# A change to a kernel

A Trainium2 kernel in Tile. Each change is traced through the code before it is run; then its result is given, and at the end why.

## The inputs

From the reference program:

~~~python
D_MODEL = 1024
BATCH = 1
SEQ = 128
DEPTH = 1
DEC_BATCH = 1
DEC_SEQ = 1024
PAST_LEN = 128
GRID_W = 64
N_HEADS_A = 8
DK_A = 64
DV_A = 2 * DK_A
E_A = N_HEADS_A * DV_A
N_HEADS_R = 8
DK_R = 64
DV_R = 2 * DK_R
E_R = N_HEADS_R * DV_R
CHUNK = 128
Q_BLOCK = 128
ROPE_BASE = 10000.0
QA_W = N_HEADS_A * 2 * DK_A
KA_W = N_HEADS_A * 2 * DK_A
VA_W = E_A
ZA_W = E_A
QR_W = N_HEADS_R * DK_R
KR_W = N_HEADS_R * DK_R
VR_W = E_R
ZR_W = E_R
IN_W = QA_W + KA_W + VA_W + ZA_W + QR_W + KR_W + VR_W + ZR_W
IN_SPLITS = (QA_W, QA_W + KA_W, QA_W + KA_W + VA_W, QA_W + KA_W + VA_W + ZA_W,
             QA_W + KA_W + VA_W + ZA_W + QR_W, QA_W + KA_W + VA_W + ZA_W + QR_W + KR_W,
             QA_W + KA_W + VA_W + ZA_W + QR_W + KR_W + VR_W)
DEEPNORM_ALPHA = (2.0 * DEPTH) ** 0.25
DEEPNORM_BETA = (8.0 * DEPTH) ** -0.25
MOD_EPS = 1e-6
LN_EPS = 1e-5
kernel_name = "diff_retention_adaln_prefix_step"
F32 = jnp.float32
_first_inputs = setup_inputs
~~~

The reference program's inputs, by name, type and shape:

~~~text
x_prompt: float32 [1, 128, 1024]
x_sample: float32 [1, 1024, 1024]
cache_attn_k: float32 [1, 1, 128, 8, 128]
cache_attn_v: float32 [1, 1, 128, 8, 128]
state_ret_fwd: float32 [1, 1, 8, 64, 128]
state_ret_bwd: float32 [1, 1, 8, 64, 128]
c: float32 [1, 1024]
c_ctx: float32 [1024]
w_mod: float32 [1, 1024, 3072]
b_mod: float32 [1, 3072]
w_in: float32 [1, 1024, 7168]
lam_params: float32 [1, 4, 64]
subln_g: float32 [1, 128]
ret_decay: float32 [1, 2, 8]
ret_gn_g: float32 [1, 1024]
w_pa: float32 [1, 1024, 1024]
w_pr: float32 [1, 1024, 1024]
w_gate: float32 [1, 1024, 2048]
b_gate: float32 [1, 2048]
w_out: float32 [1, 1024, 1024]
ln_g: float32 [1, 1024]
ln_b: float32 [1, 1024]
~~~

## The kernel

This version passes the check below. Parts that the changes do not touch are left out, as marked.

~~~python
import heapq
import math
from contextlib import ExitStack
import numpy as np
import concourse.bass as bass
import concourse.tile as tile
from concourse import mybir
from concourse._compat import with_exitstack
F32 = mybir.dt.float32
F32R = mybir.dt.float32r
AF = mybir.ActivationFunctionType
ALU = mybir.AluOpType
AX = mybir.AxisListType
PSUM = bass.MemoryType.PSUM
P = 128
D = 1024
KT = D // P
NL = 1024
NT = NL + P
NTILE = NT // P
NH = 8
CW = 384
NC = NT // CW
GRID_W = 64
ROPE_BASE = 10000.0
LAM_INIT = 0.8 - 0.6 * math.exp(-0.3 * 0)
ALPHA = 2.0 ** 0.25
MOD_EPS = 1e-6
LN_EPS = 1e-5
SWAP = [i ^ 1 for i in range(32)]
class Sched:
    LAG = 0.15
    def __init__(self):
        self.t = 0.0
        self.e = {"act": 0.0, "dve": 0.0, "pool": 0.0}
        self.q = []
# ... lines 37 to 42 stand in the diff
        return self.e[eng] + self.LAG
    def later(self, at, fn, tag=None):
        h = [fn]
        heapq.heappush(self.q, (at, self.n, h))
        self.n += 1
        if tag is not None:
            self.pend.setdefault(tag, []).append(h)
# ... lines 50 to 53 left out
    def guard(self, tag, bufs):
        h = self.pend.get(tag, [])
        while len(h) >= bufs:
            self.call(h.pop(0))
# ... lines 58 to 60 left out
    def flush(self):
        while self.q:
            t, _, h = heapq.heappop(self.q)
# ... lines 64 to 66 left out
    def bank(self, tag):
        tok = [None]
        self.banks.setdefault(tag, []).append(tok)
        return tok
    def room(self, tag, bufs):
        h = self.banks.get(tag, [])
        if len(h) < bufs:
            return 0.0
# ... lines 75 to 93 stand in the diff
                assert nxt, "no stream can go on"
                self.t = max(self.t, min(nxt))
@with_exitstack
def hybrid_step(ctx: ExitStack, tc: tile.TileContext, I: dict, O: dict):
    nc = tc.nc
    sch = Sched()
    done = {}
# ... lines 101 to 107 left out
    def act(out, in_, func=AF.Copy, after=None, **kw):
        nc.scalar.activation(out, in_, func, **kw)
        extra = sum(not isinstance(v, (int, float)) for v in kw.values())
        return sch.op("act", 0.06 + out.free_size() / 1200 + 0.09 * extra, after)
    def v_tt(out, a, b, op, after=None):
        nc.vector.tensor_tensor(out, a, b, op=op)
        return sch.op("dve", 0.07 + out.free_size() / 960, after)
    def v_ts(out, a, s1, s2, op0, op1=None, after=None, fast=False):
        kw = {} if op1 is None else {"op1": op1}
        nc.vector.tensor_scalar(out, a, s1, s2, op0=op0, **kw)
        return sch.op("dve", 0.12 + out.free_size() / (1920 if fast else 960), after)
    def v_stt(out, a, s, b, op0, op1, after=None, **kw):
        nc.vector.scalar_tensor_tensor(out, a, s, b, op0=op0, op1=op1, **kw)
        return sch.op("dve", 0.12 + a.free_size() / 960, after)
    def v_recip(out, a, after=None):
        nc.vector.reciprocal(out, a)
        return sch.op("dve", 0.07 + out.free_size() * 0.00625, after)
    def v_bn(out, a, after=None):
        nc.vector.bn_stats(out, a)
        return sch.op("dve", 0.07 + a.free_size() / 960, after)
    def p_tt(out, a, b, op, after=None):
        nc.gpsimd.tensor_tensor(out, a, b, op=op)
        return sch.op("pool", 0.2 + out.free_size() * (0.17 if op == ALU.pow else 0.00205), after)
    def p_ts(out, a, s1, op0, after=None):
        nc.gpsimd.tensor_scalar(out, a, s1, None, op0=op0)
        return sch.op("pool", 0.2 + out.free_size() * 0.002, after)
    def hi_of(out, src, after=None):
        return act(out, src, after=after)
    def lo_of(eng, out, src, hi, after=None):
        return (v_tt if eng == "v" else p_tt)(out, src, hi.bitcast(F32), ALU.subtract, after)
    def rstd_of(out, var, eps, after=None):
        f = p_ts(out, var, eps, ALU.add, after)
        return p_tt(out, out, mhalf[:, 0:out.free_size()], ALU.pow, f)
    def dma(out, in_):
        nc.sync.dma_start(out=out, in_=in_)
    Kd = tc.dram_tile((NH, P, 2, 1280), F32, name="Kd")
    Qh = tc.dram_tile((NH, P, NT), F32, name="Qh")
    Ql = tc.dram_tile((NH, P, NT), F32, name="Ql")
# ... lines 146 to 157 stand in the diff
        PS[tag] = (pool, bufs)
        sch.banks.pop(tag, None)
    def room(tag):
        return sch.room(tag, PS[tag][1])
    def psum(tag, shape=(P, 512)):
        return PS[tag][0].tile(list(shape), F32, tag=tag, name=tag), sch.bank(tag)
# ... lines 164 to 167 left out
    psum_pool(ctx, "dn", 2)
    psum_pool(ctx, "tp", 2)
    Y = big.tile([P, 2, KT, NT], F32R, name="Y")
    ident = const.tile([P, P], F32, name="ident")
    ones = const.tile([P, P], F32, name="ones")
    mhalf = const.tile([P, 16], F32, name="mhalf")
    bg = const.tile([P, 16], F32, name="bg")
    bm = const.tile([P, 24], F32, name="bm")
# ... lines 176 to 200 stand in the diff
            self.gate, self.pool2, self.pre = gate, pool2, pre
            self.raw, self.hi, self.lo = [], [], []
            self.ready = 0.0
        def load(self):
            for s in self.srcs:
                r = wp.tile([P, 1024], F32, tag="raw", name="raw", bufs=3)
                dma(r, s)
                self.raw.append(r)
        def split(self):
            for i, r in enumerate(self.raw):
                pool = self.pool2 if i else wp
                h = pool.tile([P, 1024], F32R, tag="whi", name="whi")
                l = pool.tile([P, 1024], F32R, tag="wlo", name="wlo")
                f = hi_of(h, r)
                self.ready = lo_of("p", l, r, h, f)
                self.hi.append(h)
                self.lo.append(l)
# ... lines 218 to 224 left out
        def run(self):
            yield self.ready
            hi, lo = self.views()
            if self.kind == "W":
                for c in range(NC):
                    cs = slice(c * CW, (c + 1) * CW)
                    yield room("dn")
                    if self.pre is not None:
                        self.pre(c)
                    ps, tok = psum("dn")
                    for k in range(KT):
                        self.k_step(ps[:, :CW], hi, lo, k, cs)
                        if k % 2 == 1 and k < KT - 1:
                            yield 0
                    tok[0] = self.evac(c, ps[:, :CW])
                    yield 0
            else:
                for i in range(NTILE):
                    ts = slice(i * P, (i + 1) * P)
                    yield room("dn")
                    ps, tok = psum("dn")
                    for k in range(KT):
                        h, l = hi[k // 4][:, k % 4, :], lo[k // 4][:, k % 4, :]
                        r = self.rhs()
                        mm(ps[:, :256], r[:, 0, k, ts], h, k == 0, False)
                        mm(ps[:, :256], r[:, 0, k, ts], l, False, False)
                        mm(ps[:, :256], r[:, 1, k, ts], h, False, k == KT - 1)
                        if k % 4 == 3 and k < KT - 1:
# ... lines 253 to 267 stand in the diff
                after = nxt()
                if after is not None:
                    after.load()
            else:
                after = None
            if cur.gate is not None:
                yield cur.gate
            yield from cur.run()
            cur, ahead = ahead, after
        done[mark] = True
    def y_of():
        return Y
    def phase_h(first):
        es = ExitStack()
        p0 = es.enter_context(tc.tile_pool(name="p0", bufs=1, reuse_waits="tile"))
        with es:
# ... lines 284 to 317 stand in the diff
                for g in range(2):
# ... lines 319 to 333 stand in the diff
                        kk = g * 4 + k
                        tpose(tp[:, k * P:(k + 1) * P], xt[i][:, kk * P:(kk + 1) * P])
                    act(xnT[:, g * 4:(g + 1) * 4, i * P:(i + 1) * P],
                        tp.rearrange("p (k c) -> p k c", k=4))
# ... lines 338 to 351 stand in the diff
                for k in range(KT):
                    mm(ps[:, 0:2], wm[1, j][:, k, :], sc[:, k, :], k == 0, k == KT - 1)
# ... lines 354 to 370 stand in the diff
            for k in range(KT):
                if k + 1 < KT:
                    mod(k + 1)
                for n, j in enumerate(first):
                    for c in range(NC):
                        j.k_step(acc[n][c][:, :CW], *vw[n], k, slice(c * CW, (c + 1) * CW))
        return acc
    def phase_a():
        es_ps = ExitStack()
        psum_pool(es_ps, "a", 4)
        R = {}
        P_A = {}
        def r_job(nm, p):
            def evac(c, ps):
                if c == 0:
                    R[nm, p] = P_A["pa"].tile([P, NT], F32, tag=nm, name=nm)
                f = act(R[nm, p][:, c * CW:(c + 1) * CW], ps)
                if c == NC - 1:
                    done[nm, p] = f
# ... lines 390 to 395 stand in the diff
        pa = es.enter_context(tc.tile_pool(name="pa", bufs=1, reuse_waits="tile"))
        pw2 = es.enter_context(tc.tile_pool(name="pw2", bufs=1, reuse_waits="tile"))
        P_A["pa"] = pa
        for n, j in enumerate(first):
            for c in range(NC):
                j.evac(c, acc[n][c][:, :CW])
        rc = pa.tile([P, NL], F32, name="rc")
        rsn = pa.tile([P, NL], F32, name="rsn")
        lg = pa.tile([P, 32], F32, name="lg")
        DT = pa.tile([P, NH, P], F32, name="DT")
        RE = pa.tile([P, 2, P], F32, name="RE")
        kdec = pa.tile([P, 16], F32, name="kdec")
        g128 = pa.tile([P, NH], F32, name="g128")
        def decays():
            rd = I["ret_decay"]
            dec = pa.tile([P, 32], F32, name="dec")
            dma(dec[:, 0:16], rd.rearrange("d h -> (d h)").partition_broadcast(P))
            rp = rd.rearrange("d (q two) -> two d q", two=2)
            for r in range(2):
                dst = dec[r * 64:(r + 1) * 64, 16:24].rearrange("p (d q) -> p d q", d=2)
                dma(dst, rp[r].partition_broadcast(64))
# ... lines 417 to 427 stand in the diff
            yc = pa.tile([P, 32], F32, name="yc")
            v_ts(yc, y, 0.5, None, ALU.min)
            v_ts(s, yc, -1.0, 2.0, ALU.mult, ALU.add)
            v_recip(s, s)
            v_tt(s, s, yc, ALU.mult)
            v_tt(s2, s, s, ALU.mult)
            nc.vector.memset(acc, 1.0 / 15)
            for n in (13, 11, 9, 7, 5, 3, 1):
                v_tt(acc, acc, s2, ALU.mult)
                v_ts(acc, acc, 1.0 / n, None, ALU.add)
            v_stt(lg, acc, -2.0, s, ALU.mult, ALU.mult)
            big_y = pa.tile([P, 32], mybir.dt.uint32, name="big_y")
# ... lines 440 to 456 stand in the diff
        def k_parts(dst, hb, lb):
            for m in range(2):
# ... lines 459 to 481 stand in the diff
            def evac(c, ps):
                n = min(CW, NL - c * CW)
                cs = slice(c * CW, c * CW + n)
                sch.guard("rt", 1 if c == 0 else 2)
                if c == 0:
# ... lines 487 to 493 stand in the diff
                f2 = v_tt(rt[:, :n], ps[:, :n], rc[:, cs], ALU.mult)
                if n < CW:
                    f2 = max(f2, act(rt[:, n:], ps[:, n:]))
                    if k:
                        dma(O["nk"][h], rt[:, n:])
                f3 = p_tt(sw[:, :n], sw[:, :n], rsn[:, cs], ALU.mult, f1)
                f3 = p_tt(rt[:, :n], rt[:, :n], sw[:, :n], ALU.add, max(f2, f3))
                def fin():
# ... lines 502 to 508 left out
                    if c == NC - 1:
                        hb, lb = hh.bitcast(F32), ll.bitcast(F32)
                        if k:
                            k_parts(lambda r, m: Kd[h, r, m, P:], hb, lb)
                        else:
                            dma(Qh[h], hb)
                            dma(Ql[h], lb)
                sch.later(f3, fin, "rt")
                return f2
# ... lines 518 to 525 stand in the diff
                if i == NTILE - 1:
                    nv = pa.tile([P, 256], F32, tag="nv", name="nv")
                    f = max(f, act(nv, ps))
                    dma(O["nv"][:, p * 256:(p + 1) * 256], nv)
                vd = Vd.rearrange("h p s i d -> p s i h d")
                dma(vd[:, 0, 1 + i, 2 * p:2 * p + 2], hh.bitcast(F32))
                dma(vd[:, 1, 1 + i, 2 * p:2 * p + 2], ll.bitcast(F32))
                return f
            return Job("V", [I["w_va"][p, 0], I["w_va"][p, 1]], y_of, evac, pool2=pw2)
        def vr_job(p):
            def evac(i, ps):
                if i == 0:
                    R["vr", p] = pa.tile([P, NTILE, 256], F32, tag="vr", name="vr")
                f = act(R["vr", p][:, i, :], ps)
                if i == NTILE - 1:
# ... lines 541 to 559 stand in the diff
                    rt_f = act(RT[:, d, :], RE[:, d, :], AF.Exp, scale=lg[:, 16 + d * 4 + p:17 + d * 4 + p])
                KD = [pa.tile([P, NTILE, 2, 64], F32, tag=f"KD{e}", name="KD") for e in range(2)]
                for g0, gn in GR:
                    yield room("tp")
                    tp, tok = psum("tp", (P, 4, P))
                    for i in range(gn):
                        tpose(tp[:, i, :], kr[:, (g0 + i) * P:(g0 + i + 1) * P])
# ... lines 567 to 572 left out
                for e in range(2):
# ... lines 574 to 576 left out
                    QD = pa.tile([P, NL], F32, tag="QD", name="QD")
# ... lines 578 to 582 left out
                    SS = pa.tile([P, NCH, P], F32, tag="SS", name="SS")
# ... lines 584 to 612 left out
                    def outp(g0, gn, t, _):
# ... lines 614 to 621 left out
                        for i in range(gn):
                            v_bn(stt[:, g0 + i, :], ops[:, i, :])
                            nc.vector.bn_aggr(mv[:, g0 + i, :], stt[:, g0 + i:g0 + i + 1, :])
                            f2 = sch.op("dve", 0.08)
                        tok[0] = max(f, f2)
                        return f2
                    todo = []
# ... lines 629 to 637 left out
                    f = outp(*todo.pop(0))
                    rstd = pa.tile([P, NTILE], F32, tag="rstd", name="rstd")
                    f = rstd_of(rstd, mv[:, :, 1], LN_EPS, f)
                    normed = [None]
                    def norm():
                        for c in range(NTILE):
                            normed[0] = v_ts(osb[:, c, :], osb[:, c, :], mv[:, c, 0:1], rstd[:, c:c + 1],
# ... lines 645 to 651 stand in the diff
                        for i in range(gn):
# ... lines 653 to 682 stand in the diff
            dma(dst[1, h, :, cs], ll.bitcast(F32))
            if c == NC - 1:
                done["gate_out", h, dst is OAd] = True
# ... lines 686 to 697 stand in the diff
        def load_k(h):
            t = pb.tile([P, 2, 1280], F32R, tag="K", name="K", bufs=2)
            dma(t.bitcast(F32), Kd[h])
            Kt[h] = t
        def load_v(h):
            t = pb.tile([P, 2, 10, P], F32R, tag="V", name="V", bufs=1)
            dma(t.bitcast(F32), Vd[h])
            Vt[h] = t
        def load_q(h, c):
            n = 256 if c < 4 else P
            cs = slice(c * 256, c * 256 + n)
            a = pb.tile([P, 2, 256], F32R, tag="QH", name="QH", bufs=2)
            b = pb.tile([P, 256], F32R, tag="QL", name="QL", bufs=2)
            src = Qh[h].rearrange("(m p) t -> p m t", m=2)
            for r in range(2):
                dma(a[r * 64:(r + 1) * 64, :, :n].bitcast(F32), src[:, :, cs])
            dma(b[:, :n].bitcast(F32), Ql[h, :, cs])
            Qt[h, c] = (a, b)
# ... lines 716 to 721 stand in the diff
                if c == 1 and h + 1 < NH:
                    load_k(h + 1)
                K = Kt[h]
                QH, QL = Qt[h, c]
# ... lines 726 to 735 stand in the diff
                        yield room("S")
                        S, tok = psum("S", (P, 3, 512))
                        if lat:
                            mr = slice(m * 64, m * 64 + 64)
                            for b in range(3):
                                mm(S[:, b, :CW], QH[:, m, qs], K[:, m, b * CW:(b + 1) * CW], True, False)
# ... lines 742 to 745 left out
                            f = act(E[m].rearrange("p (b k) -> p b k", b=3), S[:, :, :CW], AF.Exp, after=f,
                                    bias=nm[:, m:m + 1], accum_out=s[:, m:m + 1])
                        else:
# ... lines 749 to 754 left out
                            for m in range(2):
                                f = act(E[m][:, :P], S[:, m, :P], AF.Exp, after=f, bias=nm[:, m:m + 1],
                                        accum_out=s[:, m:m + 1])
# ... lines 758 to 767 left out
        def pv_stream():
            used = 0
            for h in range(NH):
                yield lambda: 0.0 if h < 2 or ("gate_out", h - 2, True) in done else None
                sch.guard("head", 1)
                o_sb = pz.tile([P, NT], F32, tag="o_sb", name="o_sb", bufs=2)
                rec = pb.tile([P, NT], F32, tag="rec", name="rec")
                V = Vt[h]
                for c in range(5):
# ... lines 777 to 820 left out
                    cs = slice(c * 256, c * 256 + n)
# ... lines 822 to 830 left out
                def head(h=h, o_sb=o_sb, rec=rec):
                    act(rec, rec, AF.Sqrt)
                    f = sch.op("act", 2.6)
                    OS[h] = o_sb
                    done["attn", h] = v_stt(o_sb, o_sb, subg, rec, ALU.mult, ALU.mult, f)
                sch.later(rec_f, head, "head")
            yield lambda: done.get(("attn", NH - 1))
# ... lines 838 to 845 stand in the diff
                f = act(t, ps, AF.Tanh, scale=0.5, bias=bg[:, j:j + 1])
                dma(Gd[j, :, c * CW:(c + 1) * CW], t)
                return f
            return Job("W", [I["w_gate"][j]], y_of, evac)
        D_ = {}
        def load_big(dst, src):
            for k in range(KT):
                for s in range(2):
                    dma(dst[:, s, k, :].bitcast(F32), src[s, k])
        def pa_job(j):
            t = {}
            def pre(c):
                if j == 0 and c == 0:
                    load_big(Y, ORd)
                t[c] = pz.tile([P, CW], F32, tag="gt", name="gt", bufs=2)
                dma(t[c], Gd[j, :, c * CW:(c + 1) * CW])
            def evac(c, ps):
                f = v_stt(t[c], t[c], 1.0, ps, ALU.add, ALU.mult)
                dma(Td[j, :, c * CW:(c + 1) * CW], t[c])
                return f
            return Job("W", [I["w_pa"][j]], lambda: D_["X"], evac, pre=pre)
        def w_out_load(n):
            r = wp.tile([P, 1024], F32, tag="raw", name="raw", bufs=3)
            dma(r, I["w_out"][n // 4, n % 4])
            D_["wo", n] = r
        def w_out_split(n):
# ... lines 872 to 875 left out
            f = hi_of(hs, r3)
            lo_of("v" if n % 2 else "p", ls, r3, hs, f)
        def pr_job(j):
            t = {}
            def pre(c):
                tr = pz.tile([P, CW], F32, tag="gt", name="gt", bufs=2)
                tm = pz.tile([P, CW], F32, tag="tz", name="tz", bufs=2)
# ... lines 883 to 890 stand in the diff
                tr, tm = t[c]
                f = v_stt(tr, tr, 1.0, ps, ALU.add, ALU.mult)
                v_tt(tr, tr, tm, ALU.add)
# ... lines 894 to 912 stand in the diff
            if gates:
                return g_job(gates.pop(0))
            if pas:
                return pa_job(pas.pop(0))
# ... lines 917 to 926 stand in the diff
        pd = es_d.enter_context(tc.tile_pool(name="pd", bufs=1, reuse_waits="tile"))
        X = D_["X"] = pd.tile([P, 2, KT, NT], F32R, name="X")
        psum_pool(es_d, "e", 4)
        def x_loads():
            for k in range(KT):
                yield lambda: 0.0 if ("gate_out", k, True) in done else None
                for s in range(2):
                    dma(X[:, s, k, :].bitcast(F32), OAd[s, k])
        def ada_gate():
            yield lambda: 0.0 if ("gate_out", NH - 1, True) in done else None
            yield sch.t + 5.0
            scb = [pz.tile([P, NT], F32, tag="o_sb", name="o_sb", bufs=2) for _ in range(2)]
            junk = pd.tile([P, D], F32, tag="gl", name="junk", bufs=1)
# ... lines 940 to 957 left out
            tp, tok = psum("tp")
            tpose(tp[0:16, :P], gc.rearrange("p r j -> p (r j)"))
            gt = pd.tile([16, P], F32, name="gtr")
            tok[0] = act(gt, tp[0:16, :P])
            dma(gated, gt)
            gl = D_["gl"] = pd.tile([P, D], F32, tag="gl", name="gl", bufs=1)
            dma(gl, gated[0:8].rearrange("t d -> (t d)").partition_broadcast(P))
            for nm in ("ln_g", "ln_b"):
                t = D_[nm] = pz.tile([P, NT], F32, tag="o_sb", name="o_sb", bufs=2)
# ... lines 967 to 973 stand in the diff
        lng, lnb = D_["ln_g"][:, :D], D_["ln_b"][:, :D]
        def out_stream():
            for i in range(NTILE):
                ts = slice(i * P, (i + 1) * P)
                sch.guard("y", 2)
                y = pd.tile([P, D], F32, tag="y", name="y", bufs=2)
                xt = wp.tile([P, 1024], F32, tag="raw", name="raw", bufs=3)
# ... lines 981 to 983 left out
                    gl = wp.tile([P, 1024], F32, tag="raw", name="raw", bufs=3)
# ... lines 985 to 999 left out
                mv = pd.tile([P, 2], F32, tag="mv", name="mv", bufs=2)
                nc.vector.bn_aggr(mv, st)
                rs = pd.tile([P, 1], F32, tag="rs", name="rs", bufs=2)
                f = rstd_of(rs, mv[:, 1:2], LN_EPS, f + 0.1)
                def fin(i=i, y=y, mv=mv, rs=rs):
                    for g in range(2):
                        gs = slice(g * 512, (g + 1) * 512)
                        v_stt(y[:, gs], y[:, gs], mv[:, 0:1], lng[:, gs], ALU.subtract, ALU.mult)
                        v_stt(y[:, gs], y[:, gs], rs, lnb[:, gs], ALU.mult, ALU.add)
                        dma(O["y"][i, :, gs], y[:, gs])
                sch.later(f, fin, "y")
            done["E"] = True
# ... lines 1012 to 1021 stand in the diff
    inv = (f(ROPE_BASE) ** (-np.arange(n_freq, dtype=f) / f(n_freq))).astype(f)
    n = np.arange(NL)
    ang = np.concatenate([(n // GRID_W).astype(f)[:, None] * inv, (n % GRID_W).astype(f)[:, None] * inv], axis=-1)
    cos, sin = np.cos(ang).astype(f), np.sin(ang).astype(f)
# ... lines 1026 to 1053 left out
    for nm, n in names:
# ... lines 1055 to 1059 left out
    wm = a["w_mod"][0]
# ... lines 1061 to 1110 left out
~~~

## The check

Each version is built for the chip and then run in the instruction-level simulator with its race detector on. The run must end, and the outputs must be finite and agree with the reference within bounds. A version can fail by a data race, a semaphore race, a deadlock, NaN or inf, wrong values, a read of memory that it has not written, or a refusal by the build. The simulator fills memory that was never written with NaN and refuses most reads of bytes that still belong to an earlier tile. Tile gives a tile its slot at its first write; tiles of one tag take their slots in the order in which the code first writes them, while other ready work may be reordered; a deadlock over slots is found when the kernel is built.

## Change 1, to the kernel above

~~~diff
--- before.py
+++ after.py
@@ -37,6 +37,7 @@
         self.n = 0
         self.banks = {}
         self.pend = {}
+        self.ready = {}
     def op(self, eng, cost, after=None):
         s = max(self.e[eng], self.t + self.LAG if after is None else after)
         self.e[eng] = s + cost
@@ -75,19 +76,20 @@
         tok = h[-bufs]
         return lambda: tok[0]
     def run(self, streams, until):
-        live = [[s, 0.0] for s in streams]
+        live = list(streams)
         while not until():
             self.due()
             nxt = [self.q[0][0]] if self.q else []
-            for e in live:
-                r = e[1]() if callable(e[1]) else e[1]
+            for g in live:
+                r = self.ready.get(g, 0.0)
+                r = r() if callable(r) else r
                 if r is None:
                     continue
                 if r <= self.t:
                     try:
-                        e[1] = next(e[0])
+                        self.ready[g] = next(g)
                     except StopIteration:
-                        live.remove(e)
+                        live.remove(g)
                     break
                 nxt.append(r)
             else:
@@ -146,12 +148,14 @@
     Vd = tc.dram_tile((NH, P, 2, 10, P), F32, name="Vd")
     OAd = tc.dram_tile((2, NH, P, NT), F32, name="OAd")
     ORd = tc.dram_tile((2, NH, P, NT), F32, name="ORd")
+    ONd = tc.dram_tile((NH, P, NT), F32, name="ONd")
     Gd = tc.dram_tile((16, P, NT), F32, name="Gd")
     Td = tc.dram_tile((8, P, NT), F32, name="Td")
     gated = tc.dram_tile((16, P), F32, name="gated")
     const = ctx.enter_context(tc.tile_pool(name="const", bufs=1))
     big = ctx.enter_context(tc.tile_pool(name="big", bufs=1))
     wp = ctx.enter_context(tc.tile_pool(name="wp", bufs=2))
+    pz = ctx.enter_context(tc.tile_pool(name="pz", bufs=1))
     PS = {}
     def psum_pool(es, tag, bufs):
         pool = es.enter_context(tc.tile_pool(name="ps_" + tag, bufs=bufs, space=PSUM, reuse_waits="tile"))
@@ -176,25 +180,6 @@
     subg = const.tile([P, 1], F32, name="subg")
     gng = const.tile([P, NH], F32, name="gng")
     lam = const.tile([P, 1], F32, name="lam")
-    def load_consts():
-        nc.gpsimd.memset(ones, 1.0 / P)
-        nc.gpsimd.memset(mhalf, -0.5)
-        dma(bg, I["b_gate"])
-        dma(subg, I["subln_g"])
-        dma(gng, I["ret_gn_g"])
-        p_ts(bg, bg, 0.5, ALU.mult)
-        p_ts(subg, subg, (1.0 - LAM_INIT) * 0.25, ALU.mult)
-        p_ts(gng, gng, 0.25, ALU.mult)
-    def load_lam(pool):
-        lp = pool.tile([P, 4, 64], F32, name="lp")
-        dma(lp, I["lam_params"].partition_broadcast(P))
-        pr = pool.tile([P, 2, 64], F32, name="lpr")
-        v_tt(pr, lp[:, 0:4:2, :], lp[:, 1:4:2, :], ALU.mult)
-        sm = pool.tile([P, 2], F32, name="lsm")
-        nc.vector.tensor_reduce(sm, pr, axis=AX.X, op=ALU.add)
-        act(sm, sm, AF.Exp)
-        v_tt(lam, sm[:, 0:1], sm[:, 1:2], ALU.subtract)
-        v_ts(lam, lam, LAM_INIT, None, ALU.add)
     class Job:
         def __init__(self, kind, srcs, rhs, evac, gate=None, pool2=None, pre=None):
             self.kind, self.srcs, self.rhs, self.evac = kind, srcs, rhs, evac
@@ -253,15 +238,12 @@
                             yield 0
                     tok[0] = self.evac(i, ps[:, :256])
                     yield 0
-    def dense(nxt, mark, first=None):
+    def dense(nxt, mark):
         cur = nxt()
-        if first is None:
-            cur.load()
+        cur.load()
         ahead = nxt()
-        if ahead is not None:
-            ahead.load()
-        if first is None:
-            cur.split()
+        ahead.load()
+        cur.split()
         while cur is not None:
             if ahead is not None:
                 ahead.split()
@@ -284,34 +266,30 @@
             xnT = p0.tile([P, KT, NT], F32, name="xnT")
             cond = p0.tile([P, KT, 2], F32, name="cond")
             sc = p0.tile([P, KT, 2], F32, name="sc")
-            scb = p0.tile([P, 2, D], F32, name="scb")
             sh = p0.tile([P, KT, 2], F32, name="sh")
             xt = []
+            def p0x(name):
+                return p0.tile([P, D], F32, tag="xt", name=name, bufs=6)
             def load_x(i):
-                t = p0.tile([P, D], F32, tag="xt", name="xt", bufs=6)
+                t = p0x("xt")
                 dma(t, I["x"][i])
                 xt.append(t)
             load_x(0)
             dma(ident, I["ident"])
             dma(cond, I["cond"])
-            dma(scb, I["cond_rows"].partition_broadcast(P))
-            dma(bm, I["b_mod"])
             for i in range(1, 6):
                 load_x(i)
-            load_consts()
+            nc.gpsimd.memset(ones, 1.0 / P)
+            nc.gpsimd.memset(mhalf, -0.5)
             wm = {}
             def load_wm(j):
                 for kind, nm in ((1, "w_scale"), (0, "w_shift")):
-                    t = p0.tile([P, KT, P], F32, tag="wm", name="wm", bufs=6)
+                    t = p0.tile([P, KT, P], F32, tag="wm", name="wm", bufs=5)
                     dma(t, I[nm][j] if kind else I[nm][j].rearrange("p (k c) -> p k c", c=P))
                     wm[kind, j] = t
             act(sc, cond, AF.Tanh, scale=0.5)
             v_stt(sc, sc, 1.0, cond, ALU.add, ALU.mult)
             v_ts(sc, sc, 0.5, None, ALU.mult)
-            for r in range(2):
-                th = p0.tile([P, NT], F32, tag="hf", name="hf", bufs=2)
-                act(th[:, :D], scb[:, r, :], AF.Tanh, scale=0.5)
-                v_stt(scb[:, r, :], th[:, :D], 1.0, scb[:, r, :], ALU.add, ALU.mult)
             nrm = {}
             def stats(i):
                 st = p0.tile([P, 2, 6], F32, tag="st", name="st", bufs=2)
@@ -319,15 +297,20 @@
                     v_bn(st[:, g, :], xt[i][:, g * 512:(g + 1) * 512])
                 mv = p0.tile([P, 2], F32, tag="mv", name="mv", bufs=3)
                 nc.vector.bn_aggr(mv, st)
-                rs = p0.tile([P, 1], F32, tag="rs", name="rs", bufs=3)
-                rstd_of(rs, mv[:, 1:2], MOD_EPS)
+                rs = p0.tile([P, 2], F32, tag="rs", name="rs", bufs=3)
+                rstd_of(rs[:, 0:1], mv[:, 1:2], MOD_EPS)
                 nrm[i] = (mv, rs)
+            scb = []
             stats(0)
             for i in range(NTILE):
                 if i + 1 < NTILE:
                     stats(i + 1)
                 mv, rs = nrm.pop(i)
-                v_ts(xt[i], xt[i], mv[:, 0:1], rs, ALU.subtract, ALU.mult, fast=True)
+                if i % 2:
+                    v_stt(rs[:, 1:2], mv[:, 0:1], -1.0, rs[:, 0:1], ALU.mult, ALU.mult)
+                    act(xt[i], xt[i], AF.Identity, scale=rs[:, 0:1], bias=rs[:, 1:2])
+                else:
+                    v_ts(xt[i], xt[i], mv[:, 0:1], rs[:, 0:1], ALU.subtract, ALU.mult, fast=True)
                 for g in range(2):
                     tp = psum_now("tp")
                     for k in range(4):
@@ -338,14 +321,22 @@
                 if i + 6 < NTILE:
                     load_x(i + 6)
                 if i == 2:
+                    dma(bm, I["b_mod"])
                     load_wm(0)
                     first[0].load()
                     load_wm(1)
                     first[1].load()
-                    load_wm(2)
-                    load_lam(p0)
+                if i in (2, 3):
+                    t = p0x("scb")
+                    dma(t, I["cond_rows"][i - 2].partition_broadcast(P))
+                    scb.append(t)
+                if i == 5:
+                    first[0].split()
                 if i == 6:
-                    first[0].split()
+                    for r in range(2):
+                        th = pz.tile([P, NT], F32, tag="o_sb", name="th", bufs=2)
+                        act(th[:, :D], scb[r], AF.Tanh, scale=0.5)
+                        v_stt(scb[r], th[:, :D], 1.0, scb[r], ALU.add, ALU.mult)
             first[1].split()
             def mod(j):
                 ps = psum_now("tp")
@@ -354,17 +345,16 @@
                 m1 = p0.tile([P, 2], F32, tag="mod", name="mod", bufs=2)
                 w = wm[0, j].rearrange("p k c -> p (k c)")
                 for r in range(2):
-                    junk = p0.tile([P, D], F32, tag="xt", name="junk", bufs=6)
-                    v_stt(junk, w, 0.5, scb[:, r, :], ALU.mult, ALU.mult, accum_out=sh[:, j, r:r + 1])
+                    v_stt(p0x("junk"), w, 0.5, scb[r], ALU.mult, ALU.mult, accum_out=sh[:, j, r:r + 1])
                 v_ts(m1, ps[:, 0:2], bm[:, 8 + j:9 + j], 1.0, ALU.add, ALU.add)
                 v_ts(sh[:, j, :], sh[:, j, :], bm[:, j:j + 1], None, ALU.add)
-                if j + 3 < KT:
-                    load_wm(j + 3)
-                hf = p0.tile([P, NT], F32, tag="hf", name="hf", bufs=2)
+                if j + 2 < KT:
+                    load_wm(j + 2)
+                hf = pz.tile([P, NT], F32, tag="o_sb", name="hf", bufs=2)
                 for r, (a, b) in enumerate(((0, NL), (NL, NT))):
                     v_ts(hf[:, a:b], xnT[:, j, a:b], m1[:, r:r + 1], sh[:, j, r:r + 1], ALU.mult, ALU.add, fast=True)
                 hi_of(Y[:, 0, j, :], hf)
-                lo_of("v", Y[:, 1, j, :], hf, Y[:, 0, j, :])
+                lo_of("p", Y[:, 1, j, :], hf, Y[:, 0, j, :])
             acc = [[psum_now("dn" if n == 0 and c < 2 else "a") for c in range(NC)] for n in range(2)]
             vw = [j.views() for j in first]
             mod(0)
@@ -390,6 +380,13 @@
                 return f
             return Job("W", [I["w_" + nm][p]], y_of, evac,
                        gate=lambda: 0.0 if p == 0 or ("core", 2 * p - 1) in done else None)
+        def load_small():
+            dma(bg, I["b_gate"])
+            dma(subg, I["subln_g"])
+            dma(gng, I["ret_gn_g"])
+            p_ts(bg, bg, 0.5, ALU.mult)
+            p_ts(subg, subg, (1.0 - LAM_INIT) * 0.25, ALU.mult)
+            p_ts(gng, gng, 0.25, ALU.mult)
         first = [r_job("qr", 0), r_job("kr", 0)]
         acc = phase_h(first)
         es = ExitStack()
@@ -417,11 +414,23 @@
                 dma(dec[r * 64:(r + 1) * 64, 24:32], rd[r].partition_broadcast(64))
             kx = pa.tile([P, 16], F32, name="kx")
             dma(kx, I["ret_kexp"])
+            lp = pa.tile([P, 4, 64], F32, name="lp")
+            dma(lp, I["lam_params"].partition_broadcast(P))
             dma(RE, I["ret_const"][:, 4:6])
             cst = pa.tile([P, 4, P], F32, tag="inn", name="cst", bufs=2)
             dma(cst, I["ret_const"][:, 0:4])
+            yield sch.t + 6.0
+            load_small()
+            lpr = pa.tile([P, 2, 64], F32, name="lpr")
+            v_tt(lpr, lp[:, 0:4:2, :], lp[:, 1:4:2, :], ALU.mult)
+            sm = pa.tile([P, 2], F32, name="lsm")
+            nc.vector.tensor_reduce(sm, lpr, axis=AX.X, op=ALU.add)
+            yield sch.op("dve", 0.2)
+            act(sm, sm, AF.Exp)
             y = pa.tile([P, 32], F32, name="y")
-            act(y, dec, AF.Exp, scale=math.log(2.0))
+            yield act(y, dec, AF.Exp, scale=math.log(2.0))
+            v_tt(lam, sm[:, 0:1], sm[:, 1:2], ALU.subtract)
+            v_ts(lam, lam, LAM_INIT, None, ALU.add)
             s = pa.tile([P, 32], F32, name="s")
             s2 = pa.tile([P, 32], F32, name="s2")
             acc = pa.tile([P, 32], F32, name="acc")
@@ -440,17 +449,18 @@
             v_ts(big_y, y, 0.5, None, ALU.is_gt)
             ln = pa.tile([P, 32], F32, name="ln")
             v_ts(ln, y, -1.0, 1.0, ALU.mult, ALU.add)
-            act(ln, ln, AF.Ln)
+            yield sch.e["dve"]
+            yield act(ln, ln, AF.Ln) + 2.6
             nc.vector.copy_predicated(lg, big_y, ln)
-            v_tt(kdec, kx, lg[:, 0:16], ALU.mult)
-            act(kdec, kdec, AF.Exp)
+            yield v_tt(kdec, kx, lg[:, 0:16], ALU.mult)
+            yield act(kdec, kdec, AF.Exp) + 1.3
             v_ts(kdec, kdec, 0.125, None, ALU.mult)
             act(g128, lg[:, 24:32], AF.Exp, scale=float(P))
             for h in range(NH):
-                ef = pa.tile([P, CW], F32, tag="sw", name="ef", bufs=2)
+                ef = pz.tile([P, CW], F32, tag="tz", name="ef", bufs=2)
                 eb = pa.tile([P, CW], F32, tag="rt", name="eb", bufs=2)
                 act(ef[:, :P], cst[:, 0, :], AF.Exp, scale=lg[:, h:h + 1])
-                act(eb[:, :P], cst[:, 1, :], AF.Exp, scale=lg[:, 8 + h:9 + h])
+                yield act(eb[:, :P], cst[:, 1, :], AF.Exp, scale=lg[:, 8 + h:9 + h])
                 v_tt(ef[:, :P], ef[:, :P], cst[:, 2, :], ALU.mult)
                 v_tt(eb[:, :P], eb[:, :P], cst[:, 3, :], ALU.mult)
                 v_tt(DT[:, h, :], ef[:, :P], eb[:, :P], ALU.add)
@@ -459,23 +469,29 @@
                 r, o = slice(m * 64, m * 64 + 64), slice(64 - m * 64, 128 - m * 64)
                 dma(dst(r, m), hb[r])
                 dma(dst(o, m), lb[r])
-        def cache(nm):
-            sch.guard("rt", 1)
-            t = wp.tile([P, 1024], F32, tag="raw", name="raw", bufs=3)
-            dma(t, I[nm].rearrange("p h c -> p (h c)"))
-            hh = pa.tile([P, NT], F32R, tag="qkh", name="qkh")
-            ll = pa.tile([P, NT], F32R, tag="qkl", name="qkl")
-            hi_of(hh[:, :1024], t)
-            lo_of("v", ll[:, :1024], t, hh[:, :1024])
-            hb = hh.bitcast(F32)[:, :1024].rearrange("p (h c) -> p h c", h=NH)
-            lb = ll.bitcast(F32)[:, :1024].rearrange("p (h c) -> p h c", h=NH)
-            if nm == "ck":
-                kd = Kd.rearrange("h p m c -> p m h c")
-                k_parts(lambda r, m: kd[r, m, :, 0:P], hb, lb)
-            else:
-                vd = Vd.rearrange("h p s i d -> p s i h d")
-                dma(vd[:, 0, 0], hb)
-                dma(vd[:, 1, 0], lb)
+        def cache():
+            ts = {}
+            for n, nm in enumerate(("ck", "cv")):
+                ts[nm] = pa.tile([P, NTILE * P], F32, tag=f"KD{n}", name="cache")
+                dma(ts[nm][:, :NH * P], I[nm].rearrange("p h c -> p (h c)"))
+            yield sch.t + 8.0
+            for nm in ("ck", "cv"):
+                t = ts[nm][:, :NH * P]
+                hh = pa.tile([P, NL], F32, tag="QD", name="ch")
+                ll = pa.tile([P, NL], F32, tag="SS", name="cl")
+                f = hi_of(hh.bitcast(F32R), t)
+                yield f
+                f = p_tt(ll.bitcast(F32R), t, hh, ALU.subtract, f)
+                hb = hh.rearrange("p (h c) -> p h c", h=NH)
+                lb = ll.rearrange("p (h c) -> p h c", h=NH)
+                if nm == "ck":
+                    kd = Kd.rearrange("h p m c -> p m h c")
+                    k_parts(lambda r, m: kd[r, m, :, 0:P], hb, lb)
+                else:
+                    vd = Vd.rearrange("h p s i d -> p s i h d")
+                    dma(vd[:, 0, 0], hb)
+                    dma(vd[:, 1, 0], lb)
+                yield f + 3.0
         def qk_job(kind, h):
             k = kind == "k"
             st = {}
@@ -487,7 +503,7 @@
                     st["h"] = pa.tile([P, NT], F32R, tag="qkh", name="qkh")
                     st["l"] = pa.tile([P, NT], F32R, tag="qkl", name="qkl")
                 hh, ll = st["h"], st["l"]
-                sw = pa.tile([P, CW], F32, tag="sw", name="sw", bufs=2)
+                sw = pz.tile([P, CW], F32, tag="tz", name="sw", bufs=2)
                 rt = pa.tile([P, CW], F32, tag="rt", name="rt", bufs=2)
                 nc.vector.stream_shuffle(sw[:, :n], ps[:, :n], SWAP)
                 f1 = sch.op("dve", 0.07 + n / 960)
@@ -518,8 +534,8 @@
             return Job("W", [I["w_ka" if k else "w_qa"][h]], y_of, evac)
         def v_job(p):
             def evac(i, ps):
-                hh = pa.tile([P, 2, P], F32R, tag="vh", name="vh", bufs=3)
-                ll = pa.tile([P, 2, P], F32R, tag="vl", name="vl", bufs=3)
+                hh = pz.tile([P, CW], F32R, tag="goh", name="vh", bufs=2)[:, :256].rearrange("p (h d) -> p h d", h=2)
+                ll = pz.tile([P, CW], F32R, tag="gol", name="vl", bufs=2)[:, :256].rearrange("p (h d) -> p h d", h=2)
                 p2 = ps.rearrange("p (h d) -> p h d", h=2)
                 f = hi_of(hh, p2)
                 f = lo_of("v", ll, p2, hh, f)
@@ -541,19 +557,13 @@
                     done["vr", p] = f
                 return f
             return Job("V", [I["w_vr"][p, 0], I["w_vr"][p, 1]], y_of, evac, pool2=pw2)
-        def zr_job(h):
-            def evac(c, ps):
-                return gate_out(pa, c, ps, R["on", h], ORd, h, 1)
-            return Job("W", [I["w_zr"][h]], y_of, evac, gate=lambda: done.get(("core", h)))
         GR = ((0, 4), (4, 4), (8, 1))
         NCH = NL // P
         def core():
-            decays()
+            yield from decays()
+            yield from cache()
             for p in range(4):
                 yield lambda: done.get(("vr", p))
-                if p == 1:
-                    cache("ck")
-                    cache("cv")
                 qr, kr, vr = R["qr", p], R["kr", p], R["vr", p]
                 RT = pa.tile([P, 2, P], F32, tag="RT", name="RT")
                 for d in range(2):
@@ -645,7 +655,7 @@
                                              ALU.subtract, ALU.mult, fast=True)
                     sch.later(f, norm)
                     yield lambda: normed[0]
-                    on = R["on", h] = pa.tile([P, NT], F32, tag="on", name="on", bufs=2)
+                    on = pz.tile([P, NT], F32, tag="o_sb", name="on", bufs=2)
                     for g0, gn in GR:
                         yield room("tp")
                         tp, tok = psum("tp", (P, 4, P))
@@ -653,30 +663,38 @@
                             tpose(tp[:, i, :], osb[:, g0 + i, :])
                         tok[0] = act(on[:, g0 * P:(g0 + gn) * P].rearrange("p (c i) -> p c i", i=P), tp[:, :gn],
                                      scale=gng[:, h:h + 1])
+                    dma(ONd[h], on)
                     done["core", h] = tok[0]
         jobs = []
         for p in range(4):
             if p:
                 jobs += [r_job("qr", p), r_job("kr", p)]
             jobs += [vr_job(p), qk_job("k", 2 * p), qk_job("q", 2 * p), qk_job("k", 2 * p + 1), v_job(p),
-                     qk_job("q", 2 * p + 1), zr_job(2 * p), zr_job(2 * p + 1)]
-        it = iter(jobs)
+                     qk_job("q", 2 * p + 1)]
+        last = jobs[-1].evac
+        def last_evac(c, ps):
+            f = last(c, ps)
+            if c == NC - 1:
+                done["A"] = True
+            return f
+        jobs[-1].evac = last_evac
+        todo.extend(jobs)
         dma(rc, I["rope_c"])
         dma(rsn, I["rope_s"])
-        sch.run([core(), dense(lambda: next(it, None), "A")], lambda: "A" in done)
+        sch.run([core(), stream], lambda: "A" in done and ("core", NH - 1) in done)
         sch.flush()
         es.close()
         es_ps.close()
-    def gate_out(pool, c, ps, o, dst, h, gb):
+    def gate_out(c, ps, o, dst, h):
         cs = slice(c * CW, (c + 1) * CW)
         sch.guard("tz", 2)
-        tz = pool.tile([P, CW], F32, tag="tz", name="tz", bufs=2)
+        tz = pz.tile([P, CW], F32, tag="tz", name="tz", bufs=2)
         f = act(tz, ps, AF.Tanh, scale=0.5)
         f2 = v_stt(tz, tz, 1.0, ps, ALU.add, ALU.mult, f)
-        f3 = p_tt(tz, tz, o[:, cs], ALU.mult, f2)
+        f3 = p_tt(tz, tz, o, ALU.mult, f2)
         def fin():
-            hh = pool.tile([P, CW], F32R, tag="goh", name="goh", bufs=gb)
-            ll = pool.tile([P, CW], F32R, tag="gol", name="gol", bufs=gb)
+            hh = pz.tile([P, CW], F32R, tag="goh", name="goh", bufs=2)
+            ll = pz.tile([P, CW], F32R, tag="gol", name="gol", bufs=2)
             f = hi_of(hh, tz)
             lo_of("p", ll, tz, hh, f)
             dma(dst[0, h, :, cs], hh.bitcast(F32))
@@ -686,12 +704,6 @@
         sch.later(f3, fin, "tz")
         return f2
     def phase_b():
-        es_z = ExitStack()
-        pz = es_z.enter_context(tc.tile_pool(name="pz", bufs=1, reuse_waits="tile"))
-        es = ExitStack()
-        pb = es.enter_context(tc.tile_pool(name="pb", bufs=1, reuse_waits="tile"))
-        psum_pool(es, "S", 1)
-        psum_pool(es, "o", 1)
         Kt, Vt, Qt, OS = {}, {}, {}, {}
         W = []
         state = {"tp": 0}
@@ -716,6 +728,7 @@
         seq = [(h, c) for h in range(NH) for c in range(5)]
         def softmax_stream():
             n = 0
+            yield sch.t + 8.0
             for si, (h, c) in enumerate(seq):
                 if si + 1 < len(seq):
                     load_q(*seq[si + 1])
@@ -726,10 +739,10 @@
                 lat = c < 4
                 w = 1152 if lat else P
                 for t in range(2 if lat else 1):
-                    yield lambda: 0.0 if state["tp"] >= n - 2 else None
+                    yield lambda: 0.0 if state["tp"] >= n - 3 else None
                     sch.guard("fin", 2)
                     qs = slice(t * P, (t + 1) * P)
-                    E = [pb.tile([P, 1152], F32, tag=f"E{m}", name="E", bufs=3 - m) for m in range(2)]
+                    E = [pb.tile([P, 1152], F32, tag=f"E{m}", name="E", bufs=4 - 2 * m) for m in range(2)]
                     s = pb.tile([P, 2], F32, tag="s", name="s", bufs=3)
                     nm = pb.tile([P, 2], F32, tag="nm", name="nm", bufs=3)
                     for m in range(2 if lat else 1):
@@ -838,8 +851,16 @@
             done["B"] = True
         def z_job(h):
             def evac(c, ps):
-                return gate_out(pz, c, ps, OS[h], OAd, h, 2)
+                return gate_out(c, ps, OS[h][:, c * CW:(c + 1) * CW], OAd, h)
             return Job("W", [I["w_za"][h]], y_of, evac, gate=lambda: done.get(("attn", h)))
+        def zr_job(h):
+            t = {}
+            def pre(c):
+                t[c] = pz.tile([P, CW], F32, tag="gt", name="gt", bufs=2)
+                dma(t[c], ONd[h, :, c * CW:(c + 1) * CW])
+            def evac(c, ps):
+                return gate_out(c, ps, t[c], ORd, h)
+            return Job("W", [I["w_zr"][h]], y_of, evac, pre=pre)
         def g_job(j):
             def evac(c, ps):
                 t = pz.tile([P, CW], F32, tag="gt", name="gt", bufs=2)
@@ -883,8 +904,9 @@
                 dma(tr, Gd[8 + j, :, c * CW:(c + 1) * CW])
                 dma(tm, Td[j, :, c * CW:(c + 1) * CW])
                 t[c] = (tr, tm)
-                if j == KT - 1:
-                    w_out_load(c)
+                if j == KT - 1 and c == 0:
+                    for n in range(3):
+                        w_out_load(n)
             def evac(c, ps):
                 X = D_["X"]
                 cs = slice(c * CW, (c + 1) * CW)
@@ -894,19 +916,26 @@
                 f2 = hi_of(X[:, 0, j, cs], tr, sch.e["dve"] + 0.15)
                 lo_of("v", X[:, 1, j, cs], tr, X[:, 0, j, cs], f2)
                 if j == KT - 1 and c == 1:
-                    for n in range(2):
+                    for n in range(3):
                         w_out_split(n)
                         w_out_load(n + 3)
                 return f
             return Job("W", [I["w_pr"][j]], y_of, evac, pre=pre)
         gates = list(range(16))
         zs = list(range(NH))
+        zrs = list(range(NH))
         pas = list(range(8))
         prs = list(range(8))
+        spare = 4
         def nxt():
             if zs and ("attn", zs[0]) in done:
                 return z_job(zs.pop(0))
-            if gates and ("B" in done or len(gates) > 3):
+            free = len(gates) - (0 if "B" in done else spare)
+            if free > 0 and free >= len(zrs):
+                return g_job(gates.pop(0))
+            if zrs:
+                return zr_job(zrs.pop(0))
+            if free > 0:
                 return g_job(gates.pop(0))
             if zs:
                 return z_job(zs.pop(0))
@@ -917,10 +946,14 @@
             if prs:
                 return pr_job(prs.pop(0))
             return None
+        yield nxt
+        es = ExitStack()
+        pb = es.enter_context(tc.tile_pool(name="pb", bufs=1, reuse_waits="tile"))
+        psum_pool(es, "S", 1)
+        psum_pool(es, "o", 1)
         load_k(0)
         load_q(0, 0)
         load_v(0)
-        stream = dense(nxt, "D")
         sch.run([softmax_stream(), pv_stream(), stream], lambda: "B" in done)
         es.close()
         es_d = ExitStack()
@@ -967,7 +1000,7 @@
                 dma(t[:, :D], I[nm].partition_broadcast(P))
         sch.run([x_loads(), ada_gate(), stream], lambda: "D" in done)
         sch.flush()
-        for n in range(2, 8):
+        for n in range(3, 8):
             w_out_split(n)
             if n + 3 < 8:
                 w_out_load(n + 3)
@@ -1012,10 +1045,14 @@
         sch.run([out_stream()], lambda: "E" in done)
         sch.flush()
         es_d.close()
-        es_z.close()
+    todo = []
     with tc.manual_schedule():
+        b = phase_b()
+        later_jobs = next(b)
+        stream = dense(lambda: todo.pop(0) if todo else later_jobs(), "D")
         phase_a()
-        phase_b()
+        for _ in b:
+            pass
 def _constants():
     f = np.float32
     n_freq = 16
~~~

### Trace

1. The diff, hunk by hunk.
   - `Sched` keeps each stream's wake condition in `self.ready`, keyed by generator, so a stream survives several `run` calls.
   - `ONd` (DRAM) is added. Pool `pz` moves to the outer context. `load_consts` and `load_lam` go; `load_small` and a lambda block inside `decays` replace them.
   - `dense` loses `first`. One `stream` serves both phases through `todo` and then `later_jobs`.
   - Phase h: `scb` and `junk` share tag `xt` (6 slots), `th`/`hf` use `pz` tag `o_sb` (2), `wm` falls from 6 to 5, odd tiles are normalised by `act`, and `lo_of` goes to Pool.
   - Phase A: `decays` and `cache` become generators. `ef` and `sw` move to `tz`, the V halves to `goh`/`gol`, and `on` to `o_sb` plus a store to `ONd`. `zr_job` moves to phase B.
   - Phase B: `E0` has 4 slots with the window at `n - 3`. `nxt` is reordered, and `w_out` is loaded and split three at a time.

2. `Sched.run`. Before, `live` held `[s, 0.0]`, and a second `run` would forget a stored condition. Now `self.ready[g] = next(g)` keeps it. `live.remove(g)` is followed by `break`, so the iteration is not disturbed.

3. Names across the generator. `b = phase_b(); later_jobs = next(b)` runs phase_b to `yield nxt`. `pb`, assigned after the yield, is used only after that assignment. `todo` and `stream` exist before `phase_a()` runs. `core` assigns its own `todo = []`, so it does not touch the outer list. `dense` calls `nxt()` first inside phase A's `sch.run`, after `todo.extend(jobs)`, so `ahead.load()` has a job.

4. Tag `xt`, 6 slots, run by hand. x0..x5 fill the slots. After i=0, 1, 2 come x6, x7, x8 in the slots of x0, x1, x2. Still at i=2, `if i in (2, 3)` loads scb[0], while x3..x8 all have accesses later in the code. Is that a seventh live tile, and a cycle? The write is a DMA on the sync queue; it must wait for x3. x3 was loaded earlier on that queue, `stats(3)` is already issued, and its normalisation (ACT), transposes (PE) and evacuation (ACT) need no DMA after scb[0]. `bm`, `wm` and the first weights precede it in the code. So x3 is released, scb[0] lands, and at i=3 scb[1] waits for x4 in the same way. The wait is real but not circular, provided the builder lets other engines' work pass the waiting DMA, as the statement says ready work may.

5. `junk` in `mod`: two per call, 16 in all, while both scb stay live until mod(7). The x tiles are finished, so four slots are free. Each junk ends within its own instruction, so slots drawn from the free ones suffice.

6. `wm`, 5 slots: loads 0 and 1 take 4. `mod(0)` reads both tiles of j=0, then `load_wm(2)` takes the fifth slot and a released one. The middle trip (j=3) and last (j=5, loading 7) repeat this.

7. Phase h arithmetic. `rs[:, 1:2]` = -mean·rstd, and `AF.Identity` with scale rstd and that bias gives (x - mean)·rstd. The Trainium skill's ScalarE page states out = func(scale·in + bias), with per-partition operands allowed. `mhalf` is memset before `rstd_of` reads it. `scb[r]` holds (tanh+1)·cond and the 0.5 stays in `v_stt`, as before.

8. Space in phase h, in bytes: Y 73728, wp 28672, pz 9216 + 4·3072 = 21504, constants about 1400; p0: xnT 36864, xt 24576, wm 20480, small tiles about 350. The sum is about 207570. The SBUF page of the Trainium skill gives about 208 KiB usable, 212992, so roughly 5.3 KiB remain. Phase A drops about 24576 from `pa` (on, tz, goh, gol, sw, vh, vl) against 21504 in `pz` and 1536 for lp and lpr: no growth. Phase B grows 4608 through E0; its full total is not printed.

9. `decays` beside the stream. eb has tag `rt` (2 slots) and now lives across `yield act(eb...)`. Could a `qk` evac take `rt` between? With eb live and one pending fin, rt for c=1 would be a third tile whose DVE write precedes eb's DVE reader: a cycle. The order in time decides. `vr_job(0)` comes first: 9 tiles × 24 matmuls × 256 columns, about 23 µs at 0.107 µs each, after weight splits of some 5 µs on Pool. The first `qk` evac then needs 24 more matmuls, so it comes past 30 µs. `decays` takes 6 µs, then short ACT/DVE chains with 2.6 and 1.3 µs pauses and eight short heads, about 20 µs. No interleaving is expected. The matmul cost in `mm` is not printed.

10. `cache`. KD0/KD1 tiles are 1152 floats, as [9,2,64] is. QD and SS are 1024 floats each. The second `hh` waits for the first's stores, which are earlier in the code. Core takes KD only afterwards, since `yield from cache()` precedes the p loop. The Pool operands are all SBUF. Kd columns 0..127 and Vd block 0 are still all written.

11. Constants. `subg`, `gng` and `bg` are loaded and scaled in `load_small` before core uses `gng` and before any gate job uses `bg`. `lam` is written after `yield act(y...)` and needed only in phase B.

12. `ONd`. `dma(ONd[h], on)` precedes `done["core", h]`. `zr_job.pre` has no gate on it. The order from `nxt` after the A jobs, z jobs left aside and B not done: free = 12 ≥ 8, so five gates, then zr0, a gate, zr1 and so on; zr7 is the 20th of these. The r gates tie the stream to core 5 before group 3, and only heads 6 and 7 trail, over several A jobs. zr6 comes 18 jobs after, so the row is written first. Tile orders the DRAM write and read.

13. Shared `pz` tags. `sw` and `ef` finish within one evac or head; `gt` is released in `gate_out` before the next `pre`; `goh`/`gol` are written and stored at once; `on` is strict, two slots.

14. Phase end. `sch.flush()` runs pending fins before `es.close()` frees `pa`/`pw2`. The stream is then inside a W job, whose `whi`/`wlo` are in `wp`. PSUM: dn 2 + tp 2 + a 4, later S 3 + o 1 in place of a.

15. E: at most 3 untransposed tiles plus the new one is 4 for E0. E1 keeps 2, bound by `guard("fin", 2)`; its reader is left out. `w_out`: three raws in 3 slots, three splits, loads 3..5, then 3..7. The destination lines are left out, so whether split 2 overlaps columns still read by c=2 is not visible.

16. `load_big(Y, ORd)` needs all zr fins. `pas` comes after `zs` and `gates` are empty, with 4 gates held until B, so the last zr is well behind.

17. Weighing. No certain fault appears. The riskiest places are scb[0] as a seventh `xt` tile (a slot deadlock if code order were strict across engines), then `rt` shared by eb. The first is closed by `load_x(i)` standing ahead of it and by x3's chain needing no later DMA. The forecast is a pass, with deadlock as the main alternative.

Verdict before the run: it passes the check (chance of passing: 64 in 100).

### Result

The version passed the check.

## Why change 1 passed

A near version deadlocked:

~~~text
DeadlockException: Deadlock detected!
Tile qkh_1153 (needed by I-1155, InstActivation from kernel.py::111) is waiting for a slot of tag 'qkh' (without tag= or offset=, a tile's tag is its name) of pool 'pa' (bufs=1); all of that tag's slots are held by qkh_1130.
Tile dn_1261 (needed by I-1262, InstMatmult from kernel.py::106) is waiting for a slot of tag 'dn' (without tag= or offset=, a tile's tag is its name) of pool 'ps_dn' (bufs=2); all of that tag's slots are held by dn_1179, dn_1222.
[cut]
~~~

From that version to this one:

~~~diff
--- before.py
+++ after.py
@@ -477,13 +477,12 @@
             yield sch.t + 8.0
             for nm in ("ck", "cv"):
-                sch.guard("rt", 1)
                 t = ts[nm][:, :NH * P]
-                hh = pa.tile([P, NT], F32R, tag="qkh", name="qkh")
-                ll = pa.tile([P, NT], F32R, tag="qkl", name="qkl")
-                f = hi_of(hh[:, :NH * P], t)
+                hh = pa.tile([P, NL], F32, tag="QD", name="ch")
+                ll = pa.tile([P, NL], F32, tag="SS", name="cl")
+                f = hi_of(hh.bitcast(F32R), t)
                 yield f
-                f = lo_of("p", ll[:, :NH * P], t, hh[:, :NH * P], f)
-                hb = hh.bitcast(F32)[:, :NH * P].rearrange("p (h c) -> p h c", h=NH)
-                lb = ll.bitcast(F32)[:, :NH * P].rearrange("p (h c) -> p h c", h=NH)
+                f = p_tt(ll.bitcast(F32R), t, hh, ALU.subtract, f)
+                hb = hh.rearrange("p (h c) -> p h c", h=NH)
+                lb = ll.rearrange("p (h c) -> p h c", h=NH)
                 if nm == "ck":
                     kd = Kd.rearrange("h p m c -> p m h c")
~~~

`cache()` is now a generator inside `core()`, and `run` lets `stream` issue between its yields. The place most likely to break was its two work tiles. In the near version they had tags `qkh` and `qkl`, one slot each in `pa`, the tags that a `qk_job` takes at `c == 0` and still uses at `c == NC - 1`.

After `hi_of` came `yield f`, with `lo_of` and the stores still to be issued. `sch.guard("rt", 1)` drains pending `fin` calls; it neither stops a job from taking the slot during the yield nor shows that a job's three chunks are finished.

The message names `qkh_1153`, wanted by an Activation, with the only slot held by `qkh_1130`. Which belongs to the cache is not named. Likely the holder's last uses came behind the waiter's instructions on in-order queues; the stuck `dn` banks would follow from evacuations behind them.

Here `tag="QD"` and `tag="SS"` are otherwise used in the printed code only by `core`, after `yield from cache()`. One generator opens them in turn, and ck's reads are issued before cv's first write. The sizes match: 1024 floats each.

The old kernel ran `cache` without a yield, at `p == 1` just after `vr_job(1)`. The rule comes from the message and the stated slot order.

On a chip. No chip run of this version is shown, and a pass in the simulator leaves that open.

The trace in hindsight. The forecast was right. Step 10 decided it: it checked the sizes of QD and SS and that the second `hh` waits on stores issued earlier. It followed only KD to its later owner, and never asked which stream shares the one-slot tags across `yield f`; step 17 ranked other places as riskiest. So the real risk was closed only in part.

The byte sums and the five leading gates recount correctly, and so does zr7 as 20th, counting gate and zr jobs alone.

Step 9 rests on guessed times and step 12's ONd order on job distance. Steps 9 and 15 rest partly on left-out lines. The pass settles the doubts over `scb[0]`, `rt`, ONd and the `w_out` splits for this build and simulation only; other timings are not run.

To carry over. When straight-line code becomes a generator with yields, list each one-slot tag it holds across a yield and check that no other stream can first-write that tag meanwhile; a guard on pending callbacks does not reserve the slot.
